# A change to a kernel

A Trainium2 kernel in raw Bass. Each change is traced through the code before it is run; then its result is given, and at the end why.

## The inputs

From the reference program:

~~~python
D_MODEL = 1024
BATCH = 1
SEQ = 512
DEPTH = 2
DEC_BATCH = 8
DEC_SEQ = 8
PAST_LEN = 256
PAGE_SIZE = 128
D_MIX = D_MODEL
D_CONV = D_MIX // 4
N_HEADS = 8
HEAD_DIM = 64
N_KV = 2
GROUP = N_HEADS // N_KV
D_ATT = N_HEADS * HEAD_DIM
D_POOL = D_MIX - D_CONV - D_ATT
N_POOL = 4
POOL_GD = D_POOL // N_POOL
POOL_WINDOWS = (2, 4, 8, 16)
POOL_MAX = 16
CONV_W = 31
L_BLK = 64
TOP_N = 16
WINDOW = 512
Q_BLOCK = 128
DEC_Q_BLOCK = 1
FORCE = 1e4
NEG = -1e30
TINY = 1e-30
ATT_SCALE = HEAD_DIM ** -0.5
D_FF = 2816
N_EXPERTS = 8
TOP_K = 2
D_FF_E = 1408
ALPHA = (2 * DEPTH) ** 0.25
BETA = (8 * DEPTH) ** -0.25
LN_EPS = 1e-5
OFF_GLU = 2 * D_CONV
OFF_Q = OFF_GLU + D_ATT
OFF_KC = OFF_Q + 2 * N_KV * HEAD_DIM
OFF_KS = OFF_KC + 2 * N_KV * HEAD_DIM
OFF_KW = OFF_KS + 2 * N_KV * HEAD_DIM
OFF_GATE = OFF_KW + 3 * N_HEADS
D_IN = OFF_GATE + D_POOL
IN_SPLITS = (OFF_GLU, OFF_Q, OFF_KC, OFF_KS, OFF_KW, OFF_GATE)
kernel_name = 'hymba_conv_nsa_pool_deepnorm_step'
~~~

The reference program's inputs, by name, type and shape:

~~~text
x_prompt: float32 [1, 512, 1024]
x_sample: float32 [8, 8, 1024]
cache_cmp_kv: float32 [2, 20, 128, 2, 2, 64]
cache_slc_kv: float32 [2, 20, 128, 2, 2, 64]
cache_swa_kv: float32 [2, 8, 256, 2, 2, 64]
state_conv: float32 [2, 8, 30, 256]
state_pool: float32 [2, 8, 15, 256]
page_table: int32 [8, 2]
ln_in_g: float32 [1024]
ln_in_b: float32 [1024]
w_in: float32 [2, 1024, 2072]
b_in: float32 [2, 2072]
conv_dw_w: float32 [2, 31, 256]
conv_dw_b: float32 [2, 256]
conv_ln_g: float32 [2, 256]
conv_ln_b: float32 [2, 256]
conv_pw_w: float32 [2, 256, 256]
conv_pw_b: float32 [2, 256]
cmp_pe: float32 [2, 2, 64, 64]
cmp_w: float32 [2, 2, 4096, 64]
pool_w: float32 [2, 4, 64, 64]
pool_scale: float32 [2, 256]
w_out: float32 [2, 1024, 1024]
b_out: float32 [2, 1024]
ln1_g: float32 [2, 1024]
ln1_b: float32 [2, 1024]
ln2_g: float32 [2, 1024]
ln2_b: float32 [2, 1024]
ffn_w_gu: float32 [1, 1024, 5632]
ffn_w_dn: float32 [1, 2816, 1024]
moe_w_router: float32 [1, 1024, 8]
moe_b_router: float32 [1, 8]
moe_w_gu: float32 [1, 8, 1024, 2816]
moe_w_dn: float32 [1, 8, 1408, 1024]
~~~

## The kernel

This version passes the check below. Parts that the changes do not touch are left out, as marked.

~~~python
import concourse.bass as bass
import numpy as np
from concourse import mybir
from contextlib import ExitStack
F32 = mybir.dt.float32
F32R = mybir.dt.float32r
I32 = mybir.dt.int32
ALU = mybir.AluOpType
ACT = mybir.ActivationFunctionType
AX = mybir.AxisListType
P = 128
D = 1024
KD = D // P
SEQ, NB, TB = 512, 8, 8
NS = NB * TB
TOK = SEQ + NS
HALF = TOK // 2
DEPTH = 2
HD, NKV, GRP = 64, 2, 4
NH = NKV * GRP
PAST, PAGE = 256, 128
NPG = PAST // PAGE
LB = 64
NBP, NBS = SEQ // LB, PAST // LB
NBLK = NBP + NB * NBS
CW, PW = 31, 16
ALPHA = float((2 * DEPTH) ** 0.25)
EPS = 1e-5
FLOOR, TINY, BIG = -1e29, 1e-30, 3e32
DFF, DFE, NE = 2816, 1408, 8
NFC = DFF // 256
NEC = 6
# ... lines 33 to 36 left out
UP, US = CW - 1 + SEQ, CW - 1 + TB
# ... lines 38 to 44 stand in the diff
    for name, w in widths:
# ... lines 46 to 48 left out
PAR, NPAR = columns([("bin", 17), ("cw", 2 * CW), ("cb", 2), ("clg", 2), ("clb", 2), ("pwb", 2), ("psc", 2),
                     ("bo", KD), ("g1", KD), ("b1", KD), ("g2", KD), ("b2", KD)])
# ... lines 51 to 53 left out
def schedule():
# ... lines 55 to 63 stand in the diff
        out += [(f"lm1.{l}", "lnc"), (f"lv1.{l}", "act")]
# ... lines 65 to 76 left out
    def done(ins, event=own, start=0):
        ins.then_inc(event, 1)
        counts[id(event)] = counts[id(event)] + 1 if id(event) in counts else 1
        eng.wait_ge(event, start + counts[id(event)])
    return done
def program(nc, a):
    sched = schedule()
    ZI = {name: n for n, (name, _) in enumerate(sched)}
    ctx = ExitStack()
    with ctx:
        def sb(name, width, rows=P, dt=F32):
            return ctx.enter_context(nc.sbuf_tensor(name, [rows, width], dt))
        def in_place_of_next(name, width):
# ... lines 90 to 100 stand in the diff
        WR.append(sb("w1", 4096))
        WLO = in_place_of_next("w_low", 4096)
        WR.append(sb("w2", 4096))
        HLO = in_place_of_next("h_low", KD * TOK)
        QA = sb("qarena", 5 * D)
        KVZ = sb("kvz", 4 * TOK)
        GHI = in_place_of_next("hidden_high", 4096)
        CA = sb("carena", 4096)
# ... lines 109 to 111 left out
        PA = sb("parena", 5632)
        DLB = in_place_of_next("down_low", 4096)
        BIAS = sb("bias", NH * SEQ)
# ... lines 115 to 120 stand in the diff
        PC = sb("pc", 2 * NBLK)
        CBD = sb("cblocks", NKV * NBP)
        SM = sb("sm", 96)
        BQ = sb("bq", 4 * DEPTH)
        PT = sb("pages", NB * NPG, rows=1, dt=I32)
        SLOT = sb("slot", 10, dt=I32)
        TASK = sb("task", 2 * NT + 1, rows=1, dt=I32)
        PS = ctx.enter_context(nc.psum_tensor("ps", [P, 8, 512], F32))
# ... lines 129 to 138 left out
        wgate = X[:, 5 * TOK + 2 * EXT:5 * TOK + 2 * EXT + 192].rearrange("p (k n) -> p k n", k=KD)
# ... lines 140 to 142 left out
        qp = QA[:, 0:GRP * SEQ].rearrange("p (j n) -> p j n", j=GRP)
        qs = QA[:, NKV * GRP * SEQ:].rearrange("p (a b r) -> p a b r", a=NPAIR, b=2)
# ... lines 145 to 149 left out
        cmpt = PA[:, 0:2 * (NBLK + 1) * LB].rearrange("p (c b g l) -> p c b g l", c=2, g=NKV, l=LB // 2)
# ... lines 151 to 153 left out
        ptr = PA[:, 4096:5632].rearrange("p (s n) -> p s n", s=3)
# ... lines 155 to 160 stand in the diff
        piece_raw = [WR[1][:, D * i:D * (i + 1)] for i in range(4)]
        piece_parts = [(WHI[:, D * i:D * (i + 1)], WLO[:, D * i:D * (i + 1)]) for i in range(4)]
        silu = PA[:, 4 * TOK:5 * TOK]
        sq = PA[:, 5 * TOK:7 * TOK].rearrange("p (s n) -> p s n", s=2)
        hsum = PA[:, 8 * TOK:9 * TOK]
        std = PA[:, 7 * TOK:8 * TOK]
        poolw = CA[:, 2048:2048 + 2 * P].rearrange("p (c n) -> p c n", c=2)
        pww = CA[:, 2048 + 2 * P:2048 + 6 * P].rearrange("p (c n) -> p c n", c=2)
        cstd = CA[:, 2048 + 6 * P:2048 + 6 * P + TOK]
        csq = yt[:, 6:8, :]
        bias = BIAS[:, :].rearrange("p (h n) -> p h n", h=NH)
# ... lines 172 to 181 left out
        DOWN = [(0, 0), (1, 0), (2, 0), (0, 1), (1, 1), (3, 0)]
# ... lines 183 to 191 left out
        RT = KVZ[:, 640:1664]
# ... lines 193 to 201 left out
        def par(name, l, n=0, rows=P):
            at = l * NPAR + PAR[name] + n
            return PAR_[0:rows, at:at + 1]
        def z_pair(name):
            return 2 * (ZI[name] % 4)
        def pair(name, rows=P):
# ... lines 208 to 215 left out
        def pieces(name, rows=slice(0, P)):
            b = z_pair(name)
            return [(PS[rows, b, 0:HALF], 0, HALF), (PS[rows, b + 1, 0:SEQ - HALF], HALF, SEQ),
                    (PS[rows, b + 1, SEQ - HALF:HALF], SEQ, TOK)]
        def ev(name):
            return ctx.enter_context(nc.semaphore(name))
# ... lines 222 to 224 left out
        w_loaded = [ctx.enter_context(nc.semaphore(f"w_loaded{i}")) for i in range(3)]
# ... lines 226 to 231 stand in the diff
        z_full = ev("z_full")
        act_own, dve_own, pool_own = (ctx.enter_context(nc.semaphore(n)) for n in ("act_own", "dve_own", "pool_own"))
        consts_in = ctx.enter_context(nc.semaphore("consts_in"))
        x_in = [ctx.enter_context(nc.semaphore(f"x_in{i}")) for i in range(4)]
        states_in, pages_in, mixw_in = (ctx.enter_context(nc.semaphore(n)) for n in ("states_in", "pages_in", "mixw_in"))
        pair_in = [ctx.enter_context(nc.semaphore(f"pair_in{i}")) for i in range(2)]
        pt_in, out_kv, out_state, out_past = (ctx.enter_context(nc.semaphore(n)) for n in ("pt_in", "out_kv", "out_state", "out_past"))
        ones_set, qz_zeroed, zeros_set = ev("ones_set"), ev("qz_zeroed"), ev("zeros_set")
        ln_centered, ln_squared, ln_sq_used, ln_scaled, ln_out, ln_summed, h_high = (
            ev(n) for n in ("ln_centered", "ln_squared", "ln_sq_used", "ln_scaled", "ln_out", "ln_summed", "h_high_ready"))
# ... lines 242 to 245 left out
        h_scaled, gate_spread = ev("h_scaled"), ev("gate_spread")
# ... lines 247 to 249 left out
        x_turned, xT_ready, e_full, e_silu, e_hid, eT_full, eT_ready, e_down, e_yout = (
            ctx.enter_context(nc.semaphore(n)) for n in ("x_turned", "xT_ready", "e_full", "e_silu", "e_hid", "eT_full",
                                                         "eT_ready", "e_down", "e_yout"))
        ysb_free = ctx.enter_context(nc.semaphore("ysb_free"))
        x_high, up_high_ready, up_low_ready = (ctx.enter_context(nc.semaphore(n)) for n in ("x_high_ready", "up_high_ready", "up_low_ready"))
        dve_loop, act_loop = (ctx.enter_context(nc.semaphore(n)) for n in ("dve_loop", "act_loop"))
# ... lines 256 to 271 stand in the diff
                pieces_of["o", m, l] = len(piece_read)
# ... lines 273 to 283 left out
        ln_before = {}
        for i, (n, _) in enumerate(ln_order):
# ... lines 286 to 288 left out
        def ln_done(name):
            i, before = ln_before[name]
            return before + dict(ln_order)[name]
# ... lines 292 to 316 left out
        def _(sp):
            for i in range(4):
                sp.dma_start(x[:, 2 * i:2 * i + 2, :], a["xt"][:, 2 * i:2 * i + 2, :]).then_inc(x_in[i], 16)
# ... lines 320 to 334 stand in the diff
                if n >= 2:
                    sp.wait_ge(av_done, l * T_L + tiles_through(units.index(("sample", n - 2, None, 1))))
                elif n == 1:
                    sp.wait_ge(z_full, ZI[f"pw1.{l}"] + 1)
                for b in range(2):
                    for g in range(NPG):
                        sp.dma_start(cpair[:, n % 2, 0, b, g, :],
                                     a["slc_pages"][l, bass.ds(page[(2 * n + b) * NPG + g], 1), :, :].rearrange("a p n -> (a p) n")
                                     ).then_inc(pair_in[n % 2], 16)
                sp.dma_start(cpair[:, n % 2, 1], a["swa_pairs"][l, n]).then_inc(pair_in[n % 2], 16)
            def load_piece(l, p):
                if p >= 4:
# ... lines 347 to 358 stand in the diff
                                 a["state_pool"][l, :, c]).then_inc(states_in, 16)
# ... lines 360 to 365 left out
                for b in range(NB):
                    for g in range(NPG):
                        at = NBP + b * NBS + g * (PAGE // LB)
                        sp.dma_start(cmpt[:, :, at:at + PAGE // LB],
# ... lines 370 to 389 stand in the diff
            sp.wait_ge(out_kv, 16 * 12)
            sp.wait_ge(av_done, T_L * DEPTH)
# ... lines 392 to 449 left out
        def _(pool):
# ... lines 451 to 453 left out
            done(nc.gpsimd.memset(ue[:, :, 0:CW - 1], 0.0))
# ... lines 455 to 461 stand in the diff
                    pool.wait_ge(z_free["dve"], freed(f"a{c}.{l}"))
                    pool.dma_start(a["out_conv_p"][l, c], ue[:, c, SEQ:UP]).then_inc(out_state, 16)
                    pool.dma_start(a["out_conv_s"][l, c],
                                   ue[:, c, UP:].rearrange("p (b n) -> p b n", b=NB)[:, :, TB:US]).then_inc(out_state, 16)
# ... lines 466 to 513 left out
        def _(act):
            done = in_order(act, act_own)
            def wait_z(name):
                act.wait_ge(z_full, ZI[name] + 1)
            def free_z(ins):
                done(ins, z_free["act"])
            def squares(lm, src, K, sq_):
                i, before = ln_before[lm]
                for k in range(K):
                    act.wait_ge(ln_centered, before + k + 1)
                    if k >= 2:
                        act.wait_ge(ln_sq_used, before - i + k - 1)
                    done(nc.scalar.activation(sq_[:, k % 2, :], src[:, k, :], ACT.Square), ln_squared)
            def deviation(lv, std_):
                wait_z(lv)
                free_z(nc.scalar.activation(flat(std_), pair(lv), ACT.Sqrt, bias=eps))
# ... lines 530 to 538 left out
            def shifted(lm, src, dst, b):
                for k in range(KD):
                    act.wait_ge(ln_scaled, ln_before[lm][1] + k + 1)
                    done(nc.scalar.activation(dst[:, k, :], src[:, k, :], ACT.Identity, bias=b(k)), ln_out)
# ... lines 543 to 559 stand in the diff
                        act.wait_ge(ln_out, ln_done("lm" if l == 0 else "lm2"))
                        if l == 1:
# ... lines 562 to 575 stand in the diff
                        for o in range(2):
                            done(nc.scalar.activation(cmpt[HD * o:HD * (o + 1), c, 0:NBP, g, :], rows[:, :, :, o], ACT.Copy), kc_spread)
                for c in range(2):
                    wait_z(f"p{c}.{l}")
                    for ps, lo, hi in pieces(f"p{c}.{l}"):
                        if hi <= SEQ:
                            done(nc.scalar.activation(ext[:, c, PW - 1 + lo:PW - 1 + hi], ps, ACT.Identity, bias=par("bin", l, 6 + c)))
                        else:
# ... lines 584 to 589 stand in the diff
                    src = gT[:, SEQ + 2 * TB * a_:SEQ + 2 * TB * (a_ + 1)].rearrange("p (b n) -> p b n", b=2)
                    ins = nc.scalar.activation(gx[:, a_ * P:(a_ + 1) * P].rearrange("p (b h n) -> p b h n", b=2, h=NH),
                                               src.unsqueeze(2).to_broadcast([24, 2, NH, TB]), ACT.Copy)
                    if a_ == NPAIR - 1:
# ... lines 594 to 605 stand in the diff
                    free_z(nc.scalar.activation(flat(yt[:, 6 + c, :]), pair(f"pm{c}.{l}"), ACT.Identity, scale=par("psc", l, c)))
# ... lines 607 to 661 left out
                for u in range(U_L + 3):
# ... lines 663 to 667 left out
                    for j in range(max(copies, heads)):
                        if j < copies:
# ... lines 670 to 677 stand in the diff
                act.wait_ge(o_out, O_L * (l + 1))
                for k in MIXED:
# ... lines 680 to 684 left out
                if l == 0:
# ... lines 686 to 693 left out
                    for c in range(NFC + 1):
                        for m in range(2 if c < NFC else 0):
# ... lines 696 to 699 left out
                            split_high(l, pieces_of[f"fg{m}", c] + 4)
# ... lines 701 to 707 stand in the diff
                r = P if t < 4 else NS
# ... lines 709 to 774 left out
        def _(dve):
            done = in_order(dve, dve_own)
            V = nc.vector
            def wait_z(name):
                dve.wait_ge(z_full, ZI[name] + 1)
# ... lines 780 to 790 left out
            def add_up(src, k):
                if k > 0:
                    first = src[:, 0, :] if k == 1 else hsum
                    ins = V.tensor_tensor(hsum, first, src[:, k, :], ALU.add)
                    if k == KD - 1:
# ... lines 796 to 803 stand in the diff
                    done(V.scalar_tensor_tensor(out=src[:, k, :], in0=src[:, k, :], scalar=g(k), in1=std,
                                                op0=ALU.mult, op1=ALU.mult), ln_scaled)
            def samples(ap):
                return ap.rearrange("p (b n) -> p b n", b=NB)
# ... lines 808 to 816 stand in the diff
                    dve.wait_ge(z_free["act"], freed(f"g{c}.{l}"))
                    wait_z(f"a{c}.{l}")
                    for ps, lo, hi in pieces(f"a{c}.{l}"):
                        if hi <= SEQ:
                            done(V.scalar_tensor_tensor(out=ue[:, c, CW - 1 + lo:CW - 1 + hi], in0=ps, scalar=par("bin", l, 2 + c),
                                                             in1=sig[:, c, lo:hi], op0=ALU.add, op1=ALU.mult))
                        else:
# ... lines 824 to 829 stand in the diff
                             (samples(conv[:, c, SEQ:TOK]), lambda k: samples(ue[:, c, UP:])[:, :, k:k + TB])]
                    for out_, src in views:
                        done(V.tensor_scalar(out_, src(0), par("cw", l, c * CW), par("cb", l, c), ALU.mult, ALU.add))
                    for k in range(1, CW):
                        for i, (out_, src) in enumerate(views):
# ... lines 835 to 840 stand in the diff
                dve.wait_ge(z_free["act"], freed(f"p1.{l}"))
# ... lines 842 to 856 left out
                first = pooled[:, :, 0:PW]
# ... lines 858 to 880 stand in the diff
                    ps = PS[0:HD, bk, 0:2 * (NBLK + 1)].rearrange("p (b g) -> p b g", g=NKV)
                    done(V.tensor_copy(SM[0:HD, 40:41], ps[:, NBLK, 0:1]))
                    if c == 0:
                        for g in range(NKV):
                            done(V.tensor_scalar(CBD[HD * g:HD * (g + 1), NBP * g:NBP * (g + 1)], ps[:, 0:NBP, g], SM[0:HD, 40:41], None, ALU.add))
# ... lines 886 to 896 stand in the diff
                gs = SM[:, 48:60].rearrange("p (a w) -> p a w", a=NPAIR)
# ... lines 898 to 992 left out
                def out(u):
# ... lines 994 to 1000 left out
                    else:
                        for g in range(NKV):
# ... lines 1003 to 1008 left out
                            else:
# ... lines 1010 to 1015 stand in the diff
# ... lines 1016 to 1020 left out
                    for j in range(GRP):
                        if j < to_max:
                            head_max(u, j)
                        if j < to_weigh:
# ... lines 1025 to 1030 stand in the diff
                dve.wait_ge(h_scaled, KD * (l + 1))
# ... lines 1032 to 1041 left out
                if l == 0:
# ... lines 1043 to 1047 left out
                    for c in range(NFC + 1):
# ... lines 1049 to 1060 left out
                        if c > 0:
                            for m in range(KD):
# ... lines 1063 to 1069 left out
                                if c == NFC:
# ... lines 1071 to 1077 stand in the diff
            each = lambda i: RT[:, 320 + 5 * i:325 + 5 * i]
# ... lines 1079 to 1213 left out
        def _(pe):
            M = nc.tensor.matmul
            def take(name):
                n = ZI[name]
                if n >= 4:
                    prev, owner = sched[n - 4]
                    pe.wait_ge(z_free[owner], freed(prev))
                return z_pair(name)
            def full(ins):
                ins.then_inc(z_full, 1)
            def halves():
                return [(0, slice(0, HALF)), (1, slice(HALF, TOK))]
            def product(name, steps, rows=P, normed=None):
                b = take(name)
                for i, (w, act_) in enumerate(steps):
                    if normed is not None:
                        pe.wait_ge(ln_out, normed + i + 1)
                    for n, cols in halves():
                        last = M(PS[0:rows, b + n, 0:HALF], w, act_[:, cols], start=(i == 0), stop=(i == len(steps) - 1))
                full(last)
            def means(lm, src, K, mean):
                product(lm, [(mean[:, :], src[:, k, :]) for k in range(K)])
            def variances(lm, lv, K, mean, sq_):
                before = ln_before[lm][1]
                b = take(lv)
                for k in range(K):
                    pe.wait_ge(ln_squared, before + k + 1)
                    for n, cols in halves():
                        last = M(PS[:, b + n, 0:HALF], mean[:, :], sq_[:, k % 2, cols], start=(k == 0), stop=(k == K - 1))
                    if k < K - 1:
                        last.then_inc(ln_sq_used, 1)
                full(last)
            def norm(lm, lv):
# ... lines 1247 to 1287 stand in the diff
                    b = take(f"vt{t}.{l}")
                    cols = slice(t * P, t * P + r)
# ... lines 1290 to 1295 stand in the diff
                for c in range(2):
                    product(f"pm{c}.{l}", [(poolw[:, c, :], pooled[:, c, :])])
                b = take(f"vct.{l}")
                pe.wait_ge(z_free["dve"], freed(f"cmp1.{l}"))
# ... lines 1300 to 1392 left out
                for u in range(U_L + 3):
# ... lines 1394 to 1412 left out
                    for e in range(scored, to_score):
# ... lines 1414 to 1428 stand in the diff
                    p = pieces_of["o", m, l]
# ... lines 1430 to 1561 left out
    bias = -slope[None, :, None] * dist[:, None, :]
    bias = np.where(dist[:, None, :] < 0, -1e30, bias)
# ... lines 1564 to 1600 left out
def layout(v):
    out = {}
    tok = np.concatenate([v["x_prompt"].reshape(SEQ, D), v["x_sample"].reshape(NS, D)])
    rows = lambda w: np.ascontiguousarray(w.reshape(-1, P, w.shape[-1]).transpose(1, 0, 2))
    out["xt"] = rows(np.ascontiguousarray(tok.T))
# ... lines 1606 to 1612 stand in the diff
    att = np.concatenate([256 + HD * hh + np.arange(HD) for j in range(GRP) for hh in (j, j + GRP)])
# ... lines 1614 to 1651 left out
    parts = []
# ... lines 1653 to 1678 left out
    rows = kv.reshape(DEPTH, 3, 2, NKV, HD, TOK).transpose(1, 0, 5, 2, 3, 4)
# ... lines 1680 to 1687 left out
~~~

## The check

Each version is built for the chip and then run in the instruction-level simulator with its race detector on. The run must end, and the outputs must be finite and agree with the reference within bounds. A version can fail by a data race, a semaphore race, a deadlock, NaN or inf, wrong values, a read of memory that it has not written, or a refusal by the build. The simulator fills memory that was never written with NaN and refuses most reads of bytes that still belong to an earlier tile.

## Change 1, to the kernel above

~~~diff
--- before.py
+++ after.py
@@ -38,7 +38,9 @@
 EP, ES = PW - 1 + SEQ, PW - 1 + TB
 EXT = EP + NB * ES
 NPAIR = NB // 2
+IN_ALL = 16
 SLOPE = [2.0 ** -(h + 1) for h in range(NH)]
+IN_TILES = ("g0", "g1", "a0", "a1", "ck", "cv", "sk", "sv", "wk", "wv", "p0", "p1", "q0", "q1", "q2", "q3")
 TILES = {"glu": ("g0", "g1", "a0", "a1"), "kcks": ("ck", "cv", "sk", "sv"), "kwp": ("wk", "wv", "p0", "p1"), "q": ("q0", "q1", "q2", "q3")}
 def columns(widths):
     at, out = 0, {}
@@ -55,9 +57,9 @@
     out = [("lm", "lnc"), ("lv", "act")]
     for l in range(DEPTH):
         out += [(f"{n}.{l}", "dve" if n[0] == "a" else "act") for key in ("glu", "kcks", "kwp") for n in TILES[key]]
-        out += [(f"gate.{l}", "act"), (f"cmp0.{l}", "dve"), (f"q0.{l}", "dve"), (f"q1.{l}", "dve"), (f"cm.{l}", "lnc")]
-        out += [(f"q2.{l}", "dve"), (f"q3.{l}", "dve"), (f"cvar.{l}", "act")]
-        out += [(f"vt{t}.{l}", "act") for t in range(5)]
+        out += [(f"gate.{l}", "act"), (f"cmp0.{l}", "dve"), (f"q0.{l}", "act"), (f"q1.{l}", "act"), (f"cm.{l}", "lnc")]
+        out += [(f"q2.{l}", "act"), (f"q3.{l}", "act")]
+        out += [(f"vt{t}.{l}", "act") for t in range(5)] + [(f"cvar.{l}", "act")]
         out += [(f"cmp1.{l}", "dve"), (f"pm0.{l}", "act"), (f"pm1.{l}", "act"), (f"vct.{l}", "act"), (f"gs.{l}", "dve")]
         out += [(f"pw{c}.{l}", "act") for c in range(2)]
         out += [(f"o{m}.{l}", "dve") for m in range(KD)]
@@ -90,11 +92,13 @@
             with nc.sbuf_tensor(name, [P, width], F32R) as t:
                 return t
         DHI = in_place_of_next("down_high", 4096)
+        INHI = in_place_of_next("in_high", KD * TOK)
         H = sb("h", KD * TOK)
         MHI = in_place_of_next("mixed_high", KD * TOK)
         X = sb("x", KD * TOK)
         HHI = in_place_of_next("h_high", KD * TOK)
         YT = sb("yt", KD * TOK)
+        INLO = in_place_of_next("in_low", KD * TOK)
         WHI = in_place_of_next("w_high", 4096)
         WR = [sb("w0", 4096)]
         WMID = in_place_of_next("w_middle", 4096)
@@ -115,6 +119,7 @@
         PAR_ = sb("par", DEPTH * NPAR + 2 * KD)
         CON_ = sb("con", NCON)
         MEAN = sb("mean", P)
+        GATEP = sb("gate_parts", 384, dt=F32R)
         MEANC = sb("meanc", P)
         CCT = sb("cct", 2 * NBLK)
         VC = sb("vc", P, rows=NBLK)
@@ -155,6 +160,13 @@
         MIXED = (0, 1, 6, 7, 2, 3, 4, 5)
         tiles = lambda t: t[:, :].rearrange("p (k n) -> p k n", k=KD)
         h_parts = tiles(HHI), tiles(HLO)
+        in_parts = tiles(INHI), tiles(INLO)
+        in_at = [(WR[1], WMID, 512 + D * i) for i in range(3)] + [(WR[2], WLO, 3 * D)]
+        in_raw = [raw[:, at:at + D] for raw, _, at in in_at]
+        in_w_low = [low[:, at:at + D] for _, low, at in in_at]
+        in_w_high = [WLO[:, D * i:D * (i + 1)] for i in range(3)]
+        gate_parts = [GATEP[:, 0 + 192 * i:0 + 192 * (i + 1)].rearrange("p (k n) -> p k n", k=KD) for i in range(2)]
+        cmpw = QA[:, 2048:4096].rearrange("p (l e) -> p l e", e=HD)
         mixed_parts = tiles(MHI), tiles(GLO)
         hid_parts = tuple(t[:, 0:4 * TOK].rearrange("p (s k n) -> p s k n", s=2, k=2) for t in (GHI, GLO))
         hid = PA[:, 5 * TOK:6 * TOK]
@@ -226,6 +238,10 @@
         d_loaded = [ctx.enter_context(nc.semaphore(f"d_loaded{i}")) for i in range(4)]
         dn_high_ready, dn_low_ready, eT_high_ready = (ctx.enter_context(nc.semaphore(n)) for n in ("dn_high_ready", "dn_low_ready", "eT_high_ready"))
         kc_spread = ev("kc_spread")
+        in_loaded = [ctx.enter_context(nc.semaphore(f"in_loaded{i}")) for i in range(4)]
+        cmp_in, bias_in = (ctx.enter_context(nc.semaphore(n)) for n in ("cmp_in", "bias_in"))
+        in_high, in_low, in_h_low, gate_high, gate_low, h_whole = (
+            ev(n) for n in ("in_high_ready", "in_low_ready", "in_h_low_ready", "gate_high_ready", "gate_low_ready", "h_whole_ready"))
         piece_in = [ctx.enter_context(nc.semaphore(f"piece_in{i}")) for i in range(4)]
         mixed_high, mixed_low = ev("mixed_high_ready"), ev("mixed_low_ready")
         w_high, w_low, h_low, hid_low = (ev(n) for n in ("w_high_ready", "w_low_ready", "h_low_ready", "hid_low_ready"))
@@ -256,16 +272,8 @@
         y_gathered = [ctx.enter_context(nc.semaphore(f"y_gathered{i}")) for i in range(4)]
         gate_exp, combined, dev_ready, first_picked = (ev(n) for n in ("gate_exp", "combined", "dev_ready", "first_picked"))
         fin_ready, out_y = ev("fin_ready"), [ctx.enter_context(nc.semaphore(f"out_y{i}")) for i in range(2)]
-        chunk_of = {}
-        for l in range(DEPTH):
-            for n in ["glu", "kcks", "kwp", "cmp", "q"]:
-                chunk_of[n, l] = len(chunk_of)
-        NWC = len(chunk_of)
-        last_read = {("glu", "a1"), ("kwp", "p1"), ("kcks", "sv"), ("q", "q3"), ("cmp", "cmp1")}
-        chunk_read = {}
-        for l in range(DEPTH):
-            for n, z in last_read:
-                chunk_read[chunk_of[n, l]] = z_full, ZI[f"{z}.{l}"] + 1
+        NWC = 0
+        in_read = [f"{n}.{l}" for l in range(DEPTH) for n in IN_TILES]
         pieces_of, piece_read, pieces_end = {}, [], []
         for l in range(DEPTH):
             for m in range(KD):
@@ -320,15 +328,16 @@
             sp.dma_start(PAR_[:, :], a["par"]).then_inc(consts_in, 16)
             sp.dma_start(CON_[:, :], a["con"]).then_inc(consts_in, 16)
             sp.dma_start(PT[:, :], a["page_table"]).then_inc(pt_in, 16)
-            sp.dma_start(BIAS[:, :], a["bias"]).then_inc(consts_in, 16)
-            def load_w(key, src, n=4096):
-                c = chunk_of[key]
-                if c >= 3:
-                    done, count = chunk_read[c - 3]
-                    sp.wait_ge(done, count)
-                if key == ("glu", 1):
+            def load_in(l, i):
+                n = l * IN_ALL + i
+                if i >= 4:
+                    sp.wait_ge(z_full, ZI[in_read[n - 4]] + 1)
+                elif l == 1 and i == 0:
                     sp.wait_ge(z_full, ZI[f"fd{KD - 1}.{NFC - 1}"] + 1)
-                sp.dma_start(WR[c % 3][:, 0:n], src).then_inc(w_loaded[c % 3], 16)
+                sp.dma_start(in_raw[n % 4], a["w_in"][l, i]).then_inc(in_loaded[n % 4], 16)
+            for i in range(4):
+                load_in(0, i)
+            sp.dma_start(BIAS[:, :], a["bias"]).then_inc(bias_in, 16)
             sp.wait_ge(pt_in, 16)
             page = [sp.value_load(PT[0:1, n:n + 1], min_val=0, max_val=a["cmp_pages"].shape[1] - 1) for n in range(NB * NPG)]
             def load_pair(l, n):
@@ -347,12 +356,12 @@
                     sp.wait_ge(w_low, p - 3)
                 if p == pieces_start[l]:
                     sp.wait_ge(z_full, ZI[f"cmp1.{l}"] + 1)
+                    sp.wait_ge(h_whole, KD * (l + 1))
                 sp.dma_start(piece_raw[p % 4], a["split_w"][p]).then_inc(piece_in[p % 4], 16)
             for l in range(DEPTH):
-                load_w(("glu", l), a["w_in"][l, 0])
-                load_w(("kcks", l), a["w_in"][l, 2])
-                load_w(("kwp", l), a["w_in"][l, 1])
-                sp.wait_ge(ln_out, ln_done("lm" if l == 0 else "lm2"))
+                for i in range(4 if l == 1 else 0):
+                    load_in(l, i)
+                sp.wait_ge(in_h_low, KD * (l + 1))
                 sp.dma_start(wgate, a["w_gate"][l]).then_inc(states_in, 16)
                 for c in range(2):
                     sp.dma_start(ext[:, c, EP:].rearrange("p (b n) -> p b n", b=NB)[:, :, 0:PW - 1],
@@ -370,20 +379,21 @@
                                      a["cmp_pages"][l, bass.ds(page[b * NPG + g], 1)].rearrange("a p c n -> (a p) c n")
                                      ).then_inc(pages_in, 16)
                 sp.dma_start(cmpt[:, :, NBLK], a["pe"][l]).then_inc(pages_in, 16)
-                load_w(("cmp", l), a["cmp_w"][l])
-                if l == 1:
-                    sp.wait_ge(z_full, ZI[f"fd{KD - 1}.{NFC - 1}"] + 1)
+                sp.dma_start(QA[:, 2048:4096], a["cmp_w"][l, :, 0:2048]).then_inc(cmp_in, 16)
                 sp.dma_start(poolw, a["pool_w"][l]).then_inc(mixw_in, 16)
                 sp.dma_start(pww, a["pw_w"][l]).then_inc(mixw_in, 16)
-                load_w(("q", l), a["w_in"][l, 3])
+                for i in range(4, IN_ALL):
+                    load_in(l, i)
+                sp.wait_ge(z_full, ZI[f"cmp0.{l}"] + 1)
+                sp.dma_start(QA[:, 2048:4096], a["cmp_w"][l, :, 2048:4096]).then_inc(cmp_in, 16)
                 sp.wait_ge(kc_spread, 8 * (l + 1))
                 sp.wait_ge(out_kv, 16 * 6 * (l + 1))
                 load_pair(l, 0)
                 sp.dma_start(a["out_past"][l], a["swa_cache"][l, :, TB:PAST, :]).then_inc(out_past, 16)
+                load_pair(l, 1)
+                load_pair(l, 2)
                 for p in range(pieces_start[l], pieces_start[l] + 4):
                     load_piece(l, p)
-                load_pair(l, 1)
-                load_pair(l, 2)
                 load_pair(l, 3)
                 for p in range(pieces_start[l] + 4, pieces_end[l]):
                     load_piece(l, p)
@@ -455,7 +465,7 @@
             done(nc.gpsimd.memset(SM[:, :], 0.0))
             done(nc.gpsimd.memset(CBD[:, :], 0.0))
             done(nc.gpsimd.memset(QA[:, NKV * GRP * SEQ:], 0.0), qz_zeroed)
-            pool.wait_ge(consts_in, 48)
+            pool.wait_ge(consts_in, 32)
             for l in range(DEPTH):
                 pool.wait_ge(states_in, 16 * 5 * (l + 1))
                 for c in range(2):
@@ -543,17 +553,36 @@
             def norm(lm, lv, src, dst, b):
                 deviations(lm, lv, src)
                 shifted(lm, src, dst, b)
+            def split_in_high(l, i):
+                n = l * IN_ALL + i
+                act.wait_ge(in_loaded[n % 4], 16 * (n // 4 + 1))
+                if i >= 3:
+                    wait_z(in_read[n - 3])
+                done(nc.scalar.activation(in_w_high[n % 3], in_raw[n % 4], ACT.Copy), in_high)
+            def norm_in(lm, lv, l, b):
+                squares(lm, x, KD, sq)
+                split_in_high(l, 0)
+                split_in_high(l, 1)
+                deviation(lv, std)
+                shifted(lm, x, in_parts[0], b)
+                split_in_high(l, 2)
             eps = SM[:, 42:43]
             act.wait_ge(qz_zeroed, 1)
             done(nc.scalar.activation(eps, SM[:, 41:42], ACT.Copy, bias=EPS))
             eps_last = SM[:, 43:44]
             done(nc.scalar.activation(eps_last, SM[:, 41:42], ACT.Copy, bias=EPS / ALPHA ** 2))
-            act.wait_ge(consts_in, 48)
-            norm("lm", "lv", x, h, lambda k: PAR_[:, DEPTH * NPAR + KD + k:DEPTH * NPAR + KD + k + 1])
+            act.wait_ge(consts_in, 32)
+            for l in range(DEPTH):
+                at = l * NPAR + PAR["bin"] + 12
+                done(nc.scalar.activation(BQ[:, 4 * l:4 * l + 4], PAR_[:, at:at + 4], ACT.Copy, scale=HD ** -0.5))
+            norm_in("lm", "lv", 0, lambda k: PAR_[:, DEPTH * NPAR + KD + k:DEPTH * NPAR + KD + k + 1])
             for l in range(DEPTH):
                 for c in range(2):
                     wait_z(f"g{c}.{l}")
                     free_z(nc.scalar.activation(flat(sig[:, c, :]), pair(f"g{c}.{l}"), ACT.Sigmoid, bias=par("bin", l, c)))
+                    split_in_high(l, 3 + c)
+                split_in_high(l, 5)
+                split_in_high(l, 6)
                 for c, name in enumerate(("ck", "cv")):
                     wait_z(f"{name}.{l}")
                     if c == 0:
@@ -562,14 +591,19 @@
                             act.wait_ge(out_kv, 16 * 6)
                     free_z(nc.scalar.activation(flat(kc_rows[:, c, :]), pair(f"{name}.{l}"), ACT.Identity, bias=par("bin", l, 8 + c)))
                     act.dma_start(a["out_kv"][l, c], kc_rows[:, c, :]).then_inc(out_kv, 16)
+                    split_in_high(l, 7 + c)
+                act.wait_ge(states_in, 16 * 5 * (l + 1))
+                done(nc.scalar.activation(gate_parts[0], wgate, ACT.Copy), gate_high)
                 for n, name in enumerate(("sk", "sv")):
                     wait_z(f"{name}.{l}")
                     free_z(nc.scalar.activation(flat(kvz[:, 2 + n, :]), pair(f"{name}.{l}"), ACT.Identity, bias=par("bin", l, 10 + n)))
                     act.dma_start(a["out_kv"][l, 2 + n], kvz[:, 2 + n, :]).then_inc(out_kv, 16)
+                    split_in_high(l, 9 + n)
                 for n, name in enumerate(("wk", "wv")):
                     wait_z(f"{name}.{l}")
                     free_z(nc.scalar.activation(flat(kvz[:, n, :]), pair(f"{name}.{l}"), ACT.Identity, bias=par("bin", l, 4 + n)))
                     act.dma_start(a["out_kv"][l, 4 + n], kvz[:, n, :]).then_inc(out_kv, 16)
+                    split_in_high(l, 11 + n)
                 for c in range(2):
                     for g in range(NKV):
                         rows = kc_rows[HD * g:HD * (g + 1), c, 0:SEQ].rearrange("p (b l o) -> p b l o", b=NBP, o=2)
@@ -584,6 +618,7 @@
                             free_z(nc.scalar.activation(
                                 ext[:, c, EP:].rearrange("p (b n) -> p b n", b=NB)[:, :, PW - 1:],
                                 ps.rearrange("p (b n) -> p b n", b=NB), ACT.Identity, bias=par("bin", l, 6 + c)))
+                    split_in_high(l, 13 + c)
                 wait_z(f"gate.{l}")
                 free_z(nc.scalar.activation(flat(gT), pair(f"gate.{l}", 24), ACT.Sigmoid, bias=par("bin", l, 16, 24)))
                 for a_ in range(NPAIR):
@@ -594,12 +629,34 @@
                         done(ins, gate_spread)
                     else:
                         done(ins)
+                def queries(j):
+                    name = f"q{j}.{l}"
+                    act.wait_ge(qz_zeroed, l + 1)
+                    wait_z(name)
+                    b = BQ[:, 4 * l + j:4 * l + j + 1]
+                    for ps, lo, hi in pieces(name):
+                        if hi <= SEQ:
+                            done(nc.scalar.activation(qp[:, j, lo:hi], ps, ACT.Identity, bias=b, scale=HD ** -0.5))
+                        else:
+                            for g in range(NKV):
+                                rows = slice(HD * g, HD * g + HD)
+                                for b2 in range(2):
+                                    at = b2 * HD + g * 32 + j * TB
+                                    ins = nc.scalar.activation(qs[rows, :, b2, at:at + TB],
+                                                               ps[rows, :].rearrange("p (a b n) -> p a b n", a=NPAIR, b=2)[:, :, b2, :],
+                                                               ACT.Identity, bias=b[rows, :], scale=HD ** -0.5)
+                                    (free_z if g == 1 and b2 == 1 else done)(ins)
+                queries(0)
+                split_in_high(l, 15)
+                queries(1)
+                queries(2)
                 squares(f"cm.{l}", conv, 2, csq)
-                deviation(f"cvar.{l}", cstd)
+                queries(3)
                 for t in range(5):
                     r = P if t < 4 else NS
                     wait_z(f"vt{t}.{l}")
                     free_z(nc.scalar.activation(vg[0:r, t, :], PS[0:r, z_pair(f"vt{t}.{l}"), 0:280], ACT.Copy))
+                deviation(f"cvar.{l}", cstd)
                 affine(f"cm.{l}", conv, conv, 2, "clg", "clb", l, ACT.Silu)
                 for c in range(2):
                     wait_z(f"pm{c}.{l}")
@@ -670,8 +727,8 @@
                             copy_tile(u - 3, j)
                         if j < heads:
                             exp(u - 1, j)
-                    if 4 <= u < 4 + KD:
-                        m = u - 4
+                    if 1 <= u < 1 + KD:
+                        m = u - 1
                         done(nc.scalar.activation(h[:, m, :], h[:, m, :], ACT.Identity, bias=par("bo", l, m), scale=ALPHA), h_scaled)
                     elif 16 <= u < 20:
                         split_high(l, pieces_start[l] + u - 16)
@@ -701,7 +758,7 @@
                             split_high(l, pieces_of[f"fu{m}", c] + 4)
                         for k in range(2 if c > 0 else 0):
                             split_high(l, pieces_of[k, c - 1] + 4)
-                    norm("lm2", "lv2", x, h, lambda k: par("b2", 0, k))
+                    norm_in("lm2", "lv2", 1, lambda k: par("b2", 0, k))
             wait_z("rl")
             free_z(nc.scalar.activation(flat(logits), pair("rl", NE), ACT.Copy))
             for t in range(5):
@@ -796,8 +853,14 @@
                         done(ins, ln_summed)
                     else:
                         done(ins)
-            def norm(lm, lv, src, g):
+            def split_in_low(l, i):
+                n = l * IN_ALL + i
+                dve.wait_ge(in_high, n + 1)
+                done(V.tensor_tensor(in_w_low[n % 4], in_raw[n % 4], in_w_high[n % 3].bitcast(F32), ALU.subtract), in_low)
+            def norm(lm, lv, src, g, l=None):
                 center(lm, src, KD)
+                for i in range(2 if l is not None else 0):
+                    split_in_low(l, i)
                 dve.wait_ge(z_free["act"], freed(lv))
                 done(V.reciprocal(std, std))
                 for k in range(KD):
@@ -808,9 +871,17 @@
             for k in range(KD):
                 dve.wait_ge(x_in[k // 2], 16)
                 add_up(x, k)
-            dve.wait_ge(consts_in, 48)
-            norm("lm", "lv", x, lambda k: PAR_[:, DEPTH * NPAR + k:DEPTH * NPAR + k + 1])
+            dve.wait_ge(consts_in, 32)
+            norm("lm", "lv", x, lambda k: PAR_[:, DEPTH * NPAR + k:DEPTH * NPAR + k + 1], 0)
             for l in range(DEPTH):
+                for k in range(KD):
+                    at = DEPTH * NPAR + KD + k
+                    b = PAR_[:, at:at + 1] if l == 0 else par("b2", 0, k)
+                    dve.wait_ge(ln_out, ln_before["lm" if l == 0 else "lm2"][1] + k + 1)
+                    done(V.scalar_tensor_tensor(out=in_parts[1][:, k, :], in0=x[:, k, :], scalar=b,
+                                                in1=in_parts[0][:, k, :].bitcast(F32), op0=ALU.add, op1=ALU.subtract), in_h_low)
+                for i in range(2, 5):
+                    split_in_low(l, i)
                 if l == 1:
                     dve.wait_ge(out_state, 16 * 8)
                 for c in range(2):
@@ -824,6 +895,8 @@
                             free_z(V.scalar_tensor_tensor(out=samples(ue[:, c, UP:])[:, :, CW - 1:], in0=samples(ps),
                                                           scalar=par("bin", l, 2 + c), in1=samples(sig[:, c, lo:hi]),
                                                           op0=ALU.add, op1=ALU.mult))
+                    if c == 0:
+                        split_in_low(l, 5)
                 dve.wait_ge(states_in, 16 * 5 * (l + 1))
                 for c in range(2):
                     views = [(conv[:, c, 0:SEQ], lambda k: ue[:, c, k:k + SEQ]),
@@ -835,6 +908,12 @@
                             ins = V.scalar_tensor_tensor(out=out_, in0=src(k), scalar=par("cw", l, c * CW + k), in1=out_,
                                                          op0=ALU.mult, op1=ALU.add)
                             (done(ins, conv_done) if k == CW - 1 and i == 1 else done(ins))
+                        taps = c * CW + k
+                        if taps % 5 == 1 and taps // 5 < IN_ALL - 6:
+                            split_in_low(l, 6 + taps // 5)
+                        if taps == 23:
+                            dve.wait_ge(gate_high, l + 1)
+                            done(V.tensor_tensor(gate_parts[1], wgate, gate_parts[0].bitcast(F32), ALU.subtract), gate_low)
                 dve.wait_ge(ln_out, ln_done("lm" if l == 0 else "lm2"))
                 done(V.memset(ext[:, :, 0:PW - 1], 0.0))
                 dve.wait_ge(states_in, 16 * 5 * (l + 1))
@@ -858,23 +937,6 @@
                 invt = CON_[:, CON["invt"]:CON["invt"] + 2 * PW].rearrange("p (c n) -> p c n", c=2)
                 done(V.tensor_tensor(first, win_b[:, :, PW - 1:2 * PW - 1], invt, ALU.mult))
                 done(V.tensor_tensor(first, first, ext[:, :, PW - 1:2 * PW - 1], ALU.subtract), pooled_ready)
-                def queries(j):
-                    name = f"q{j}.{l}"
-                    dve.wait_ge(qz_zeroed, l + 1)
-                    wait_z(name)
-                    b = par("bin", l, 12 + j)
-                    for ps, lo, hi in pieces(name):
-                        if hi <= SEQ:
-                            done(V.tensor_scalar(qp[:, j, lo:hi], ps, b, HD ** -0.5, ALU.add, ALU.mult))
-                        else:
-                            for g in range(NKV):
-                                rows = slice(HD * g, HD * g + HD)
-                                for b2 in range(2):
-                                    at = b2 * HD + g * 32 + j * TB
-                                    ins = V.tensor_scalar(qs[rows, :, b2, at:at + TB],
-                                                          ps[rows, :].rearrange("p (a b n) -> p a b n", a=NPAIR, b=2)[:, :, b2, :],
-                                                          b[rows, :], HD ** -0.5, ALU.add, ALU.mult)
-                                    (free_z if g == 1 and b2 == 1 else done)(ins)
                 def blocks(c):
                     wait_z(f"cmp{c}.{l}")
                     bk = z_pair(f"cmp{c}.{l}")
@@ -886,11 +948,7 @@
                     done(V.tensor_scalar(cct[0:HD, c, :], ps[:, 0:NBLK, 0], SM[0:HD, 40:41], None, ALU.add))
                     free_z(V.tensor_scalar(cct[HD:P, c, :], ps[:, 0:NBLK, 1], SM[0:HD, 40:41], None, ALU.add))
                 blocks(0)
-                queries(0)
-                queries(1)
                 center(f"cm.{l}", conv, 2)
-                queries(2)
-                queries(3)
                 scale(f"cvar.{l}", conv, 2, cstd)
                 blocks(1)
                 wait_z(f"gs.{l}")
@@ -1010,6 +1068,7 @@
                                 done(ins)
                     group[0] += 1
                 dve.wait_ge(out_state, 16 * 8 * (l + 1))
+                dve.wait_ge(bias_in, 16)
                 for u in range(U_L + 4):
                     to_max = to_weigh = 0
                     if u < U_L:
@@ -1025,6 +1084,11 @@
                             weigh(u - 2, j)
                     if u >= 4 and u % 2 == 1:
                         out(u - 4)
+                    if 2 <= u < 2 + KD:
+                        m = u - 2
+                        dve.wait_ge(h_scaled, KD * l + m + 1)
+                        done(V.scalar_tensor_tensor(out=h[:, m, :], in0=in_parts[1][:, m, :].bitcast(F32), scalar=ALPHA, in1=h[:, m, :],
+                                                    op0=ALU.mult, op1=ALU.add), h_whole)
                     if 16 < u <= 20:
                         split_low(l, pieces_start[l] + u - 17)
                 assert entry[0] == (l + 1) * S_L
@@ -1071,7 +1135,7 @@
                                     add_up(x, m)
                             for k in range(2):
                                 split_low(l, pieces_of[k, c - 1] + 4)
-                    norm("lm2", "lv2", x, lambda k: par("g2", 0, k))
+                    norm("lm2", "lv2", x, lambda k: par("g2", 0, k), 1)
             dve.wait_ge(moe_in, 32)
             mc = lambda name: MC[:, MCON[name]:MCON[name] + NE]
             cols = lambda i: RT[:, 40 * i:40 * i + 40].rearrange("p (t e) -> p t e", e=NE)
@@ -1247,41 +1311,59 @@
                 pe.wait_ge(ln_summed, NORM[lm] + 1)
                 product(lm, [(MEAN[:, :], hsum)])
                 variances(lm, lv, KD, MEAN, sq)
-            def weights(key):
-                c = chunk_of[key]
-                pe.wait_ge(w_loaded[c % 3], 16 * (c // 3 + 1))
-                return WR[c % 3][:, :].rearrange("p (k n) -> p k n", k=KD)
+            def split_product(name, steps, split=None, rows=P):
+                b = take(name)
+                for i, ((w_hi, w_lo), (a_hi, a_lo)) in enumerate(steps):
+                    if split is not None:
+                        pe.wait_ge(split[0], split[1] + i + 1)
+                    for j, (w, act_) in enumerate(((w_hi, a_hi), (w_hi, a_lo), (w_lo, a_hi))):
+                        for n, cols in halves():
+                            last = M(PS[0:rows, b + n, 0:HALF], w, act_[:, cols], start=(i == j == 0), stop=(i == len(steps) - 1 and j == 2))
+                full(last)
             pe.wait_ge(ones_set, 1)
             norm("lm", "lv")
             for l in range(DEPTH):
-                def project(key, names, normed=None):
-                    w = weights((key, l))
+                def in_weights(i):
+                    n = l * IN_ALL + i
+                    pe.wait_ge(in_low, n + 1)
+                    return [w.rearrange("p (k n) -> p k n", k=KD) for w in (in_w_high[n % 3], in_w_low[n % 4])]
+                def project(*names):
                     for name in names:
-                        i = TILES[key].index(name)
-                        product(f"{name}.{l}", [(w[:, k, i * P:(i + 1) * P], h[:, k, :]) for k in range(KD)],
-                                normed=normed if i == 0 else None)
+                        w_hi, w_lo = in_weights(IN_TILES.index(name))
+                        split_product(f"{name}.{l}", [((w_hi[:, k, :], w_lo[:, k, :]), [part[:, k, :] for part in in_parts]) for k in range(KD)])
+                def project_first():
+                    first = [(f"{name}.{l}", take(f"{name}.{l}"), in_weights(i)) for i, name in enumerate(("g0", "g1"))]
+                    for k in range(KD):
+                        pe.wait_ge(ln_out, ln_before["lm" if l == 0 else "lm2"][1] + k + 1)
+                        for name, b, parts in first:
+                            for j, w in enumerate(parts):
+                                for n, cols in halves():
+                                    M(PS[:, b + n, 0:HALF], w[:, k, :], in_parts[0][:, k, cols], start=(k == j == 0), stop=False)
+                    for at, (name, b, parts) in enumerate(first):
+                        for k in range(KD):
+                            if at == 0:
+                                pe.wait_ge(in_h_low, KD * l + k + 1)
+                            for n, cols in halves():
+                                last = M(PS[:, b + n, 0:HALF], parts[0][:, k, :], in_parts[1][:, k, cols], start=False, stop=(k == KD - 1))
+                        full(last)
                 def compress(c):
-                    ch = chunk_of["cmp", l]
-                    pe.wait_ge(w_loaded[ch % 3], 16 * (ch // 3 + 1))
-                    w = WR[ch % 3][:, :].rearrange("p (c l e) -> p c l e", c=2, e=HD)
+                    pe.wait_ge(cmp_in, 16 * (2 * l + c + 1))
                     b = take(f"cmp{c}.{l}")
                     for i in range(LB // 2):
-                        last = M(PS[0:HD, b, 0:2 * (NBLK + 1)], w[:, c, i, :], cmpt[:, c, :, :, i].rearrange("p b g -> p (b g)"),
+                        last = M(PS[0:HD, b, 0:2 * (NBLK + 1)], cmpw[:, i, :], cmpt[:, c, :, :, i].rearrange("p b g -> p (b g)"),
                                  start=(i == 0), stop=(i == LB // 2 - 1))
                     full(last)
-                project("glu", TILES["glu"], normed=ln_before["lm" if l == 0 else "lm2"][1])
-                project("kcks", TILES["kcks"])
-                project("kwp", TILES["kwp"])
-                pe.wait_ge(states_in, 16 * 5 * (l + 1))
-                product(f"gate.{l}", [(wgate[:, k, :], h[:, k, :]) for k in range(KD)], rows=24)
+                project_first()
+                project("a0", "a1", *TILES["kcks"], *TILES["kwp"])
+                pe.wait_ge(gate_low, l + 1)
+                split_product(f"gate.{l}", [([part[:, k, :] for part in gate_parts], [part[:, k, :] for part in in_parts]) for k in range(KD)], rows=24)
                 pe.wait_ge(pages_in, 16 * (NB * NPG + 1) * (l + 1))
                 pe.wait_ge(kc_spread, 8 * (l + 1))
                 compress(0)
-                project("q", ("q0", "q1"))
+                project("q0", "q1")
                 pe.wait_ge(conv_done, 2 * (l + 1))
                 means(f"cm.{l}", conv, 2, MEANC)
-                project("q", ("q2", "q3"))
-                variances(f"cm.{l}", f"cvar.{l}", 2, MEANC, csq)
+                project("q2", "q3")
                 pe.wait_ge(z_free["act"], freed(f"gate.{l}"))
                 for t in range(5):
                     r = P if t < 4 else NS
@@ -1290,6 +1372,7 @@
                     nc.tensor.transpose(PS[0:r, b, 0:P], kvz[:, 3, cols], ident)
                     nc.tensor.transpose(PS[0:r, b, P:2 * P], kvz[:, 1, cols], ident)
                     full(nc.tensor.transpose(PS[0:r, b, 256:280], gT[:, cols], ident[0:24, 0:24]))
+                variances(f"cm.{l}", f"cvar.{l}", 2, MEANC, csq)
                 compress(1)
                 pe.wait_ge(mixw_in, 32 * (l + 1))
                 pe.wait_ge(pooled_ready, l + 1)
@@ -1414,15 +1497,6 @@
                         scores(u, e)
                 pe.wait_ge(s_read, S_L * (l + 1))
                 pe.wait_ge(o_out, O_L * (l + 1))
-                def split_product(name, steps, split=None):
-                    b = take(name)
-                    for i, ((w_hi, w_lo), (a_hi, a_lo)) in enumerate(steps):
-                        if split is not None:
-                            pe.wait_ge(split[0], split[1] + i + 1)
-                        for j, (w, act_) in enumerate(((w_hi, a_hi), (w_hi, a_lo), (w_lo, a_hi))):
-                            for n, cols in halves():
-                                last = M(PS[:, b + n, 0:HALF], w, act_[:, cols], start=(i == j == 0), stop=(i == len(steps) - 1 and j == 2))
-                    full(last)
                 def piece(p, at):
                     return tuple(w[:, at:at + P] for w in piece_parts[p % 4])
                 for m in range(KD):
@@ -1606,7 +1680,8 @@
     heads = [512 + HD * hh + np.arange(HD) for j in range(GRP) for hh in (j, j + GRP)]
     order = {"glu": np.r_[256:512, 0:256], "kwp": np.r_[1536:1792, 1816:2072], "kcks": np.r_[1024:1536], "q": np.concatenate(heads)}
     gate = np.r_[1792:1816]
-    out["w_in"] = np.stack([np.stack([rows(w[:, order[n]]).reshape(P, -1) for n in ("glu", "kwp", "kcks", "q")]) for w in v["w_in"]])
+    out["w_in"] = np.stack([np.stack([rows(w[:, order[n][P * i:P * (i + 1)]]).reshape(P, -1) for n in ("glu", "kcks", "kwp", "q") for i in range(4)])
+                            for w in v["w_in"]])
     out["w_gate"] = np.stack([rows(w[:, gate]) for w in v["w_in"]])
     cw = v["cmp_w"].reshape(DEPTH, 2, LB // 2, 2, HD, HD)
     out["cmp_w"] = np.ascontiguousarray(cw.transpose(0, 3, 4, 1, 2, 5)).reshape(DEPTH, P, 4096)
~~~

### Trace

1. The hunks, in order.
 - Constants: `IN_ALL = 16` and the 16 names of `IN_TILES`.
 - Schedule: q tiles move to owner "act"; `cvar` moves behind the `vt` tiles.
 - Buffers: `INHI` over `H`, `INLO` over `w0` and the start of `w1`, and a new `GATEP`.
 - Views: `in_raw`, `in_w_low`, `in_w_high`, `gate_parts`, and `cmpw` in `QA[:, 2048:4096]`.
 - Semaphores: `in_loaded`, `cmp_in`, `bias_in`, `in_high`, `in_low`, `in_h_low`, `gate_high`, `gate_low`, `h_whole`. The `chunk_of` table goes.
 - SP: `load_in` replaces `load_w`; the bias load gets its own semaphore; pairs 1 and 2 move before the pieces.
 - Pool: its constants wait becomes 32.
 - ACT: `split_in_high`, `norm_in`, `queries`, the gate high part, and earlier residual scaling.
 - DVE: `split_in_low`, the low part of h, splits among the conv taps, the gate low part, and `h_whole`.
 - PE: three-term products for the input tiles and gate, with `project_first` for g0 and g1.
 - Host: `w_in` is packed as 16 tiles per layer.

2. Do the aliased places overlap? `INLO` has 8*576 = 4608 columns: all 4096 of `w0`, then `w1[0:512]`. `in_at` uses `w1[512:3584]` in three slots and `w2[3072:4096]` as the fourth. `in_w_high` uses `w2[0:3072]`. These are disjoint. `cmpw` occupies `QA` 2048..4095, between `qp` (0..2047) and `qs` (4096..5119). The visible users do not collide.

3. Does the host order match? The host packs glu, kcks, kwp, q, four tiles each. `IN_TILES` gives g0 g1 a0 a1, ck cv sk sv, wk wv p0 p1, q0..q3. PE projects in that order. Closed.

4. Can a raw slot be reloaded early? `load_in` for i >= 4 waits for `z_full` of `in_read[n - 4]`. For n=4 that is g0, whose product reads the low weights of slot 0. PE had waited for `in_low`, which follows ACT's read of the raw slot. High slot n%3 waits for `in_read[n-3]`, and that product implies the DVE read too. For layer 1, `load_in(1, 0)` waits for the last fd product. Closed.

5. Is X overwritten before DVE makes the low part of h? SP waits for `in_h_low` at `KD * (l + 1)` before writing `wgate` and `ext`. The g0 product also waits for all eight `in_h_low` increments before `full`, so ACT's `sig` write follows. Closed.

6. Layer 0, first trips. ACT does high 0 and 1 inside `norm_in`, and high 2 after `shifted`. DVE does low 0 and 1 in `norm`, then low 2, 3, 4 after h-low. High 3 needs g0 and high 4 needs g1. `project_first` needs only low 0 and 1 plus h-low, so both products complete. `load_in(0, 4)` needs only g0. After a0's evacuation DVE does low 5, whose high 5 needs a0. There is no cycle here, and `in_low` stands at 6.

7. The remaining ten low splits (6..15) sit in the conv loop: `for k in range(1, CW)`, `taps = c * CW + k`, `if taps % 5 == 1 and taps // 5 < IN_ALL - 6: split_in_low(l, 6 + taps // 5)`. With CW = 31:
 - c=0, k=1..30: taps 1, 6, 11, 16, 21, 26 give splits 6, 7, 8, 9, 10, 11.
 - c=1, k=1..30: taps run 32..61. Taps 36, 41, 46 give splits 13, 14, 15. Tap 51 gives 51//5 = 10, which is refused by `< 10`.
 
 Is tap 31, which would give split 12, ever reached? It needs c=1, k=0, and k starts at 1. The k=0 tap is the `tensor_scalar` before the loop and has no split beside it. Split 12 is never issued.

8. Could another call supply it? The printed calls are indices 0 and 1 in `norm`, `range(2, 5)`, index 5 at c=0, and the conv loop. Layer 0 therefore gives 6 + 6 + 3 = 15 increments of `in_low`, not 16.

9. Do the engines reach the shortage, or stop earlier? At taps 1, 6, 11, 16 and 21, low 6..10 wait for high 7..11 counts. ACT issues those highs after a1, ck, cv, sk and sv respectively. `gate_high` comes after cv, so DVE's wait at tap 23 is met. High 11 needs wk, whose low 8 came at tap 11. High 12 follows wv. High 13 follows p0, whose low 10 exists, and high 14 follows p1, whose low 11 exists. DVE issues splits 13 and 14, so `in_low` reaches 14.

10. PE then does gate and `cmp0`, and comes to q0 with n=12 and `pe.wait_ge(in_low, n + 1)` at 13. The thirteenth increment is that of split 13, so the wait passes. Slot 0 still holds raw q0 weights, so the third term adds roughly a whole extra product: q0 is wrong. Is this also a race? High 13 follows high 12 on ACT through its completion waits, and high 12 waited for `in_loaded` of the same DMA. The DMA data is thus ordered before PE's read. It is a wrong value rather than an unordered access.

11. After q0, ACT runs `queries(0)` and high 15, which needs q0 and `in_loaded` of n=15, itself waiting only for p1. DVE's split 15 at tap 46 follows, and `in_low` becomes 15. q1 (needs 14) and q2 (needs 15) pass. q3 has n=15 and needs `in_low >= 16`. PE stops there.

12. Can a layer 1 split free it? DVE's next `split_in_low` calls are in `norm("lm2", ...)`, behind layer 0 attention and the FFN. After conv, DVE needs the `cvar` and `cmp1` products, which PE issues behind q3. ACT waits for q3 in `queries(3)`. SP needs `cmp1.0` before its pieces. Nothing increments `in_low` again, so the wait is permanent.

13. Remaining places. BIAS is waited for by `dve.wait_ge(bias_in, 16)` before attention. `h_whole` gets 8 increments per layer, from u=2..9, each behind `h_scaled`. The gate's low split follows `gate_high`. Each closes. GATEP adds 384*4 = 1536 bytes per partition; the full total cannot be formed from the printed lines.

14. Weighing. The missing split 12 first makes q0 wrong in PSUM, but no output comparison happens before the run ends. The same omission leaves `in_low` at 15 when q3 needs 16, on every schedule. The forecast is a deadlock in layer 0 at q3. A build refusal on an unseen limit is the smaller alternative.

Verdict before the run: it deadlocks (chance of passing: 2 in 100).

### Result

The version read memory that it had not written, or went out of bounds.

~~~text
RuntimeError: Attempt to read data for sbuf tensor w_middle (id: 16) accessed memory that's potentially conflicting with
  - w1 (line 90, 
~~~

## Trying a fix

Steps 7 and 10 found it: `w_middle` is slot 0's low view (`in_w_low[0]`), `w1` (line 90, then cut) the raw bytes q0 reads instead. Every split needs a reached tap: remainder 2 does. The `h_scaled` activation likewise reads `h` over `in_high`'s bytes.

~~~diff
--- before.py
+++ after.py
@@ -730,5 +730,5 @@
                     if 1 <= u < 1 + KD:
                         m = u - 1
-                        done(nc.scalar.activation(h[:, m, :], h[:, m, :], ACT.Identity, bias=par("bo", l, m), scale=ALPHA), h_scaled)
+                        done(nc.scalar.activation(h[:, m, :], in_parts[0][:, m, :].bitcast(F32), ACT.Identity, bias=par("bo", l, m), scale=ALPHA), h_scaled)
                     elif 16 <= u < 20:
                         split_high(l, pieces_start[l] + u - 16)
@@ -910,5 +910,5 @@
                             (done(ins, conv_done) if k == CW - 1 and i == 1 else done(ins))
                         taps = c * CW + k
-                        if taps % 5 == 1 and taps // 5 < IN_ALL - 6:
+                        if taps % 5 == 2 and taps // 5 < IN_ALL - 6:
                             split_in_low(l, 6 + taps // 5)
                         if taps == 23:
~~~

Taps 2, 7, 12, 17, 22, 27, 32, 37, 42 and 47 give splits 6 to 15, so `in_low` reaches 16 per layer. Each waits only for earlier tiles; split 15 needs q0, which needs split 12. The residual keeps its bytes but reads them through their writer. The remaining risk is attention, which no run has reached: the moved pair loads before the pieces rest on unprinted unit order. Passing is likelier than not. Chance of passing: 77 in 100.

The patched version passed the check.

The run confirms that with remainder 2 the kernel completes and its values agree; on a chip it was not run. `w_middle` lies under the low views of slots 0, 1 and 2, not of slot 0 alone; that the refused read is q0's in slot 0 follows from the missing split 12, not from the message. The patch cures the missing split and keeps every overlap of the change. The first run stopped before the residual, and the `h_scaled` hunk was not tested alone, so that a second fault stood there is not proven. That hunk reads the same bytes under another name, so it can quiet only the simulator's check and changes nothing that a chip would do.

## Why change 1 failed

The deciding rule comes from the check and its message: most reads of bytes that another tensor wrote last are refused, even where a count lets the reader through. Before the change no such read could arise here. `weights` handed PE views of `WR`, the name the DMA had written, and the norm wrote `h` under the name that the residual read.

A chip has no such ownership check. By the code it would multiply by raw weights in place of the low part and then wait for ever at q3, with `in_low` at 15 of 16 (not run).

The trace in hindsight. Steps 7 to 10 reached the cause, and their counts hold on recount. Step 10 rightly found the read ordered, but went wrong on its outcome: "It is a wrong value rather than an unordered access." It assumed that the simulator would let the matmul read raw bytes. The stated check refuses most reads of bytes that belong to another tile, and `in_at` pairs `WR[1]` with `WMID`, so DMA and PE name the same place differently. Step 14 then passed over q0 because "no output comparison happens before the run ends", and ranked the q3 hang first although step 10 had placed the bad read earlier. That hang comes from the same omission, and the patched version does not have it.

Step 13 closed `h_whole` on counts alone. In the failing version ACT reads `h[:, m, :]` for the residual, while `norm_in` now writes `in_parts[0]`, the `in_high` view over `H`. That is likely a second ownership fault, later than q0. The patched version reads those bytes under the name that wrote them, but no run showed the fault.

To carry over. When work that later readers count on is spread over loop trips, list every index that the trip formula produces. For the consumer of a missing one, and for any other read of bytes that have two names, ask which name last wrote them, before following the semaphore count to a later hang.
